# A change to a kernel

A Trainium2 kernel in raw Bass. Each change is traced through the code before it is run; then its result is given, and at the end why.

## The inputs

From the reference program:

~~~python
D_MODEL = 2048
BATCH = 1
SEQ = 256
DEPTH = 1
GRID_W = 64
CTX_LEN = 256
HEAD_DIM = 128
NA_HEADS = 8
RET_HEADS = 8
NA_WIDTH = NA_HEADS * HEAD_DIM
RET_WIDTH = RET_HEADS * HEAD_DIM
MIX_WIDTH = NA_WIDTH + RET_WIDTH
WIN_ROWS = 8
WIN_COLS = 16
RET_CHUNK = 128
ROPE_BASE = 10000.0
N_EXPERTS = 16
EXPERT_FF = 1024
CAPACITY_FACTOR = 2
N_MOD = 6
EPS = 1e-6
NEG_INF = -1e30
KV_COLS = 2 * NA_WIDTH + 2 * RET_WIDTH
IN_COLS = KV_COLS + NA_WIDTH + 2 * RET_WIDTH
LAT_SPLITS = (NA_WIDTH, 2 * NA_WIDTH, 2 * NA_WIDTH + RET_WIDTH, KV_COLS, KV_COLS + NA_WIDTH, KV_COLS + NA_WIDTH + RET_WIDTH)
CTX_KV_SPLITS = (NA_WIDTH, 2 * NA_WIDTH, 2 * NA_WIDTH + RET_WIDTH)
CTX_Q_SPLITS = (NA_WIDTH, NA_WIDTH + RET_WIDTH)
kernel_name = 'hybrid_natten_retention_ecmoe_dit_block'
_drawn_inputs = setup_inputs
def setup_inputs(seed: int = 0) -> dict:
    key = jax.random.key(seed)
    ks = jax.random.split(key, 24)
    f32 = jnp.float32
    def nrm(k, shape, scale):
        return jax.random.normal(k, shape, f32) * scale
    gamma0 = 1.0 - 2.0 ** (-5.0 - jnp.arange(RET_HEADS, dtype=f32))
    decay_logit = jnp.log(gamma0) - jnp.log1p(-gamma0)
    return {
        'x': nrm(ks[0], (BATCH, SEQ, D_MODEL), 1.0),
        'c': nrm(ks[1], (BATCH, D_MODEL), 1.0),
        'ctx': nrm(ks[2], (BATCH, CTX_LEN, D_MODEL), 1.0),
        'c_ctx': nrm(ks[3], (D_MODEL,), 1.0),
        'w_mod': nrm(ks[4], (DEPTH, D_MODEL, N_MOD * D_MODEL), 0.5 * D_MODEL ** -0.5),
        'b_mod': nrm(ks[5], (DEPTH, N_MOD * D_MODEL), 0.02),
        'norm_mix_w': 1.0 + nrm(ks[6], (DEPTH, D_MODEL), 0.02),
        'norm_ffn_w': 1.0 + nrm(ks[7], (DEPTH, D_MODEL), 0.02),
        'w_in': nrm(ks[8], (DEPTH, D_MODEL, IN_COLS), D_MODEL ** -0.5),
        'na_rpb': nrm(ks[9], (DEPTH, NA_HEADS, 2 * WIN_ROWS - 1, 2 * WIN_COLS - 1), 0.1),
        'ret_decay_fwd': decay_logit[None] + nrm(ks[10], (DEPTH, RET_HEADS), 0.1),
        'ret_decay_bwd': decay_logit[None] + nrm(ks[11], (DEPTH, RET_HEADS), 0.1),
        'ret_gn_w': 1.0 + nrm(ks[12], (DEPTH, RET_WIDTH), 0.02),
        'w_out': nrm(ks[13], (DEPTH, MIX_WIDTH, D_MODEL), MIX_WIDTH ** -0.5),
        'w_router': nrm(ks[14], (DEPTH, D_MODEL, N_EXPERTS), D_MODEL ** -0.5),
        'w_gate': nrm(ks[15], (DEPTH, N_EXPERTS, D_MODEL, EXPERT_FF), D_MODEL ** -0.5),
        'w_up': nrm(ks[16], (DEPTH, N_EXPERTS, D_MODEL, EXPERT_FF), D_MODEL ** -0.5),
        'w_down': nrm(ks[17], (DEPTH, N_EXPERTS, EXPERT_FF, D_MODEL), EXPERT_FF ** -0.5),
        'final_norm_w': 1.0 + nrm(ks[18], (D_MODEL,), 0.02),
    }
def setup_inputs(seed=0):
    import zlib
    import numpy as np
    out = dict(_drawn_inputs(seed))
    spreads = {}
    factors = {'b_mod': 3.121,
     'norm_mix_w': 8.0,
     'norm_ffn_w': 8.0,
     'na_rpb': 25.631,
     'ret_gn_w': 8.0,
     'final_norm_w': 8.061}
    for name, (base, spread) in spreads.items():
        noise = np.random.default_rng([zlib.crc32(name.encode()), seed]).standard_normal(out[name].shape)
        drawn = base * np.exp(spread * noise) if base else spread * noise
        out[name] = __import__('jax').numpy.asarray(drawn.astype(out[name].dtype))
    for name, factor in factors.items():
        out[name] = (out[name] * factor).astype(out[name].dtype)
    return out
~~~

## The kernel

This version passes the check below. Parts that the changes do not touch are left out, as marked.

~~~python
from contextlib import ExitStack
import concourse.bass as bass
import numpy as np
from concourse import mybir
F32 = mybir.dt.float32
F32R = mybir.dt.float32r
BF16 = mybir.dt.bfloat16
ALU = mybir.AluOpType
ACT = mybir.ActivationFunctionType
AX_X = mybir.AxisListType.X
P = 128
D = 2048
KC = D // P
SEQ = 256
# ... lines 15 to 19 left out
E = 16
FF = 1024
CAP = 32
FC = FF // P
COL = {"kn": 0, "vn": 1024, "kr": 2048, "vr": 3072, "qn": 4096, "qr": 5120, "gr": 6144}
BLOCKS = [(kind, g) for fam in (("kn", "qn", "vn"), ("kr", "qr", "vr", "gr")) for g in range(2) for kind in fam]
NB = len(BLOCKS)
NO = D // 512
MOD_BEFORE = 8
# ... lines 29 to 84 left out
def host_constants():
# ... lines 86 to 90 left out
    ident = np.eye(P)
# ... lines 92 to 100 left out
    stack = np.tile(np.eye(CAP), (4, 1))
# ... lines 102 to 105 left out
    spread = np.concatenate([np.tile(ident[:, 32 * e:32 * e + 32], (1, 4)) for e in range(4)], 1)
# ... lines 107 to 118 left out
def build(nc, x, x_cols, cond, w_mod_a, w_mod_b, b_row, w_in, rpb, w_out,
# ... lines 120 to 123 left out
    ring = at("ring", 0, [8, 2048])
# ... lines 125 to 140 left out
    h2n = at("h2n", 112, [2, D])
# ... lines 142 to 144 left out
    gup = at("gup", 144, [4, 512])
    sgate = at("sgate", 152, [FC, CAP])
    hT = at("hT", 153, [FC, CAP])
# ... lines 148 to 152 left out
    yy = at("yy", 160, [4, 512])
    spare = at("spare", 160, [4096])
    tmp = at("tmp", 172, [4, 512])
    tg = at("tg", 176, [SEQ])
    oha = at("oha", 177, [2, P])
    pb = at("pb", 180, [2, 512])
    gcur = at("gcur", 180, [SEQ])
    spread = at("spread", 181, [4, P])
# ... lines 161 to 168 left out
    fwb = at("fwb", 190, [D])
# ... lines 170 to 178 left out
    ones = more("ones", [P])
# ... lines 180 to 186 left out
    ss = more("ss", [8])
    rs = more("rs", [8])
# ... lines 189 to 196 left out
    ident = small[:, 0:128]
# ... lines 198 to 200 left out
    stack = small[:, 672:704]
# ... lines 202 to 221 left out
    bank = [es.enter_context(nc.psum_tensor(f"bank{i}", [P, 512], F32)) for i in range(8)]
    def sem(name):
        return es.enter_context(nc.semaphore(name))
# ... lines 225 to 235 left out
    out_done = sem("out_done")
# ... lines 237 to 259 left out
    shift_in, shift_pe = sem("shift_in"), sem("shift_pe")
    r_pe, r_dve, r_act = sem("r_pe"), sem("r_dve"), sem("r_act")
    lg_pe, lg_copied = sem("lg_pe"), sem("lg_copied")
    og_ok, og_pe, tg_ok = sem("og_ok"), sem("og_pe"), sem("tg_ok")
    down_begun = sem("down_begun")
    moe_used, gathered, xg_dve = sem("moe_used"), sem("gathered"), sem("xg_dve")
# ... lines 266 to 271 stand in the diff
    item_at = {it: n for n, it in enumerate(items)}
    slot, fill, fills, free_at = [], [], [0] * 12, [-99] * 12
    for n, item in enumerate(items):
        kind, b, q = item
        usable = [0, 1, 2, 3]
        if n < item_at["w", PAIRED, 0]:
# ... lines 278 to 297 left out
    before = {}
# ... lines 299 to 323 left out
    def slot_buf(s):
        return ring[:, s, :] if s < 8 else (ring_b if s < 10 else ring_c)[:, s % 2, :]
    def moe_item(g, ei, i):
        first = isinstance(g, int) and g == ei == 0
        if first and i == RING:
            return spare[:, :], spare_full, 16
        n = i if first and i < RING else i - 1
        d = moe_pairs[n % RING]
        return pair_buf(d), ring_full[2 * d], g * (16 * 8) + (fills[2 * d] + 16 * (2 * ei + n // RING + 1))
# ... lines 333 to 338 stand in the diff
    out_v = out[0].rearrange("(t p) d -> t p d", p=P)
    block = es.enter_context(nc.Block())
    @block.sync
    def _(sp):
        for j in range(4):
            sp.dma_start(xnT[:, 4 * j:4 * j + 4, :].rearrange("p k t -> p (k t)"), x_cols[j]).then_inc(tok_in[j], 16)
        for n, (kind, b, q) in enumerate(items):
            if fill[n] > 16:
                k0, b0, q0 = items[max(i for i in range(n) if slot[i] == slot[n])]
                if k0 == "mod" and b0 < MOD_BEFORE:
                    sp.wait_ge(mod_item_used, 4 * b0 + q0 + 1)
                elif k0 == "mod":
                    sp.wait_ge(mod_mac, KC * (b0 - MOD_BEFORE) + 2 * q0 + 2)
                else:
                    sp.wait_ge(lo_split, place(b0, 4 * q0 + 3) + 1)
            if kind == "mod" and b < MOD_BEFORE:
                src = w_mod_a[b, q]
            elif kind == "mod":
                src = w_mod_b[b - MOD_BEFORE, q]
            else:
                src = w_in[b, q] if b < NB else w_out[b - NB, q]
            sp.dma_start(slot_buf(slot[n]), src).then_inc(ring_full[slot[n]], 16)
        def expert_item(e, i, at_):
            d = moe_pairs[at_ % RING]
            src = (w_gate, w_up, w_down)[i // 4][bass.ds(e, 1), i % 4]
            sp.dma_start(pair_buf(d), src.rearrange("a p n -> (a p) n")).then_inc(ring_full[2 * d], 16)
        def last_down_item(j):
            s = 2 * moe_pairs[(7 + j // 2) % RING] + j % 2
            sp.dma_start(slot_buf(s), w_down_last[j]).then_inc(ring_full[s], 16)
        for i in range(RING):
            d = moe_pairs[i]
            if i == 0:
                sp.wait_ge(ret_out, 8)
                sp.wait_ge(ret_gated, 2)
            if d < 2:
                for s in (2 * d, 2 * d + 1):
                    _, b0, q0 = items[max(n for n in range(n_items) if slot[n] == s)]
                    sp.wait_ge(lo_split, place(b0, 4 * q0 + 3) + 1)
            if d == 4:
                sp.wait_ge(chunk_used, CHUNKS * (NB + NO))
            if d == 5:
                sp.wait_ge(r_pe, 1)
            expert_item(0, i, i)
        sp.wait_ge(h_sq, 2 * NO)
        sp.dma_start(spare[:, :], w_up[0, RING - 4]).then_inc(spare_full, 16)
        for n in range(RING + 1, 13):
            sp.wait_ge(moe_used, n - RING)
            expert_item(n // 12, n % 12, n - 1)
        with sp.Fori(0, E - 2) as e:
            for n in range(13, 25):
                sp.wait_ge(moe_used, e * 12 + (n - RING + 1))
                if n in (16, 20):
                    sp.sem_inc(down_begun, 1)
                expert_item(e + n // 12, n % 12, n - 1)
        for i in range(1, 8):
            sp.wait_ge(moe_used, 12 * (E - 1) + i - RING + 1)
            expert_item(E - 1, i, i - 1)
        for j in range(8):
# ... lines 397 to 410 stand in the diff
        def mod_item(i, q):
            if i >= 2 and q == 0:
                pe.wait_ge(mod_add, i - 1)
            wait_item(pe, ("mod", i, q))
            w = slot_buf(slot[item_at["mod", i, q]]).rearrange("p (k c) -> p k c", k=4)
            for quad in range(4):
                last = mm(bank[6 + i % 2][32 * quad:32 * quad + 32, :], csT[:, 4 * q + quad, :],
                          w[:, quad, :], start=q == 0, stop=q == 3)
            last.then_inc(mod_item_used, 1)
        def mod_sums(i):
            if i < MOD_BEFORE:
# ... lines 422 to 424 left out
                for j in range(4):
                    last = mm(bank[6 + i % 2][:, 2 * j:2 * j + 2], part[:, i % 2, P * j:P * j + P], sel, start=True, stop=True)
            else:
# ... lines 428 to 430 left out
                for half in range(2):
                    if (i - 4) // 2 in (2, 5):
                        quad = 2 * (i % 2) + half
                        last = mm(bank[7][32 * quad:32 * quad + 1, :], ones[:, 0:1], acc[:, 512 * half:512 * half + 512], start=True, stop=True)
                    else:
                        for i2 in range(4 * half, 4 * half + 4):
                            last = mm(bank[7][:, 2 * i2:2 * i2 + 2], acc[:, ffn_dims(i2)], ones[:, 0:2], start=True, stop=True)
            last.then_inc(mod_small, 1)
        def project(b, k, tiles=None):
# ... lines 440 to 447 left out
            for t in range(tiles_of(b)) if tiles is None else tiles:
# ... lines 449 to 451 left out
                cols = slice(P * t, P * t + P)
                if is_direct(b):
                    n = SEQ if BLOCKS[b][0] == "qn" else 2 * SEQ
                    to = ps[:, query_cols(b, t)] if BLOCKS[b][0] == "qn" else ps
                    shared = b == 1
                    mm(to, wh[:, cols], hi[:, k, 0:n], start=k == 0 and not (shared and t >= 2), stop=False)
                    mm(to, wl[:, cols], hi[:, k, 0:n], start=False, stop=False)
                    last = mm(to, wh[:, cols], lo[:, k, 0:n], start=False, stop=k == KC - 1 and not (shared and t < 2))
                else:
                    mm(ps, hi[:, k, cols], wh, start=k == 0, stop=False)
                    mm(ps, hi[:, k, cols], wl, start=False, stop=False)
                    last = mm(ps, lo[:, k, cols], wh, start=False, stop=k == KC - 1)
# ... lines 464 to 478 left out
        def na_scores(g, u):
# ... lines 480 to 486 left out
            mm(bank[4 + u % 2][:, :], qT[:, hh, P * qt:P * qt + P], kT[:, hh, :], start=True, stop=True).then_inc(na_score, 1)
# ... lines 488 to 495 left out
        def na_values(g, u):
# ... lines 497 to 504 left out
            for kt in range(4):
                last = mm(bank[7][:, 0:SEQ], vv[:, kt, P * (u // 2):P * (u // 2) + P], pT[:, (u // 2) % 2, kt, :],
                          start=kt == 0, stop=kt == 3)
            last.then_inc(na_out, 1)
        def ret_scores(g, hh):
# ... lines 510 to 515 left out
            for kt in range(4):
                last = mm(bank[4 + kt // 2][:, SEQ * (kt % 2):SEQ * (kt % 2) + SEQ], kT[:, hh, P * kt:P * kt + P],
                          qT[:, hh, :], start=True, stop=True)
            last.then_inc(ret_score, 1)
        def ret_values(g, hh):
# ... lines 521 to 529 left out
            for it in range(2):
                for kt in range(4):
                    last = mm(bank[6 + hh % 2][:, P * it:P * it + P], pT[:, hh % 2, kt, P * it:P * it + P],
                              vv[:, kt, P * hh:P * hh + P], start=kt == 0, stop=kt == 3)
            last.then_inc(ret_out, 1)
        def ret_turn(g):
            pe.wait_ge(ret_gated, g + 1)
            pe.wait_ge(mod_add, sums_by(10 + 4 * g, 8))
            for hh in range(4):
                for it in range(2):
                    last = nc.tensor.transpose(bank[6 + hh // 2][:, SEQ * (hh % 2) + P * it:SEQ * (hh % 2) + P * it + P],
                                               pb[:, it, P * hh:P * hh + P], ident)
            last.then_inc(ret_turned, 1)
        def row_on_all(m, quad, dst):
            return mm(dst, ones[32 * quad:32 * quad + 1, :], mrow[32 * quad:32 * quad + 1, m, :], start=True, stop=True)
        def token_sums(j):
            pe.wait_ge(folded, j + 1)
            for t in range(4):
                last = mm(bank[5][:, t:t + 1], stat[:, j, P * t:P * t + P], ones[:, 0:1], start=j == t == 0, stop=j == 3 and t == 3)
            last.then_inc(token_sq, 1)
# ... lines 550 to 558 stand in the diff
            token_sums(j)
            keep_clock(5 if j < 3 else 1)
        pe.wait_ge(c_act, 2)
        mod_item(0, 0)
        mod_item(0, 1)
        pe.wait_ge(diag_ok, 1)
        mm(bank[4][:, :], ones[:, :], diag, start=True, stop=True).then_inc(rstd_pe, 1)
        mod_item(0, 2)
        mod_item(0, 3)
        keep_clock(2)
        mod_sums(0)
        keep_clock(10)
# ... lines 571 to 583 left out
        def turn_stream(cb):
# ... lines 585 to 587 left out
            for t in range(2):
                pe.wait_ge(h_ready, 2 * cb + (2 if cb == NO - 1 else t + 1))
                for i in range(4):
                    k = 4 * cb + i
                    bk = bank[(0 if cb == NO - 1 else 6) + i // 2]
                    last = nc.tensor.transpose(bk[:, SEQ * (i % 2) + P * t:SEQ * (i % 2) + P * t + P],
                                               h[:, t, ffn_dims(k)], ident)
            last.then_inc(h_turned, 1)
        def router_chunks(j):
# ... lines 597 to 601 left out
            for quad in range(4):
                last = mm(bank[4][32 * quad:32 * quad + 32, 0:SEQ], wr_pad[:, 4 * j + quad, :], hTT[:, 4 * j + quad, :],
                          start=j == 0, stop=j == NO - 1)
            return last
        for b in range(PAIRED, NB + NO):
            for k in range(KC):
# ... lines 608 to 641 left out
                if b == NB + 1 and k == 9:
                    pe.wait_ge(shift_in, 1)
                    pe.wait_ge(ht_act, 1)
                    mm(bank[6][:, 0:E], ones[:, :], shift_sum, start=True, stop=True).then_inc(shift_pe, 1)
# ... lines 646 to 659 left out
        for t in range(2):
            last = nc.tensor.transpose(bank[0][0:E, P * t:P * t + P], aff[:, t, :], ident)
# ... lines 662 to 664 left out
        for cb in range(4):
            row_on_all(1, cb, bank[m5_bank[cb]][:, :]).then_inc(row_bc, 1)
        pe.wait_ge(r_dve, 3)
        for i in range(2):
            for t in range(2):
                last = nc.tensor.transpose(bank[1][:, E * (2 * i + t):E * (2 * i + t) + E],
                                           affT[0:16, 1 + i, P * t:P * t + P], ident[0:16, 0:16])
# ... lines 672 to 674 left out
        for t in range(2):
            srcs = [(ones_b, eq_b[:, 0, :])] * (t == 1) + [(tri_b, eq_b[:, t, :]), (ones_b, gt_b[:, 0, :]), (ones_b, gt_b[:, 1, :])]
            for i, (l, r) in enumerate(srcs):
                last = mm(bank[4][:, E * t:E * t + E], l[:, :], r, start=i == 0, stop=i == len(srcs) - 1)
        last.then_inc(r_pe, 1)
        pe.wait_ge(r_dve, 5)
        for t in range(2):
            srcs = [(ones_b, sel_b[:, 0, :])] * (t == 1) + [(tri_b, sel_b[:, t, :])]
            for i, (l, r) in enumerate(srcs):
                last = mm(bank[5][:, E * t:E * t + E], l[:, :], r, start=i == 0, stop=i == len(srcs) - 1)
        last.then_inc(r_pe, 1)
        def gather(g, j):
            for k in range(2 * j, 2 * j + 2):
                for t in range(2):
                    last = mm(bank[2 + j % 2][:, P * (k % 2):P * (k % 2) + P], h2n[:, t, ffn_dims(k)],
                              oh[:, t, bass.ds(g * P, P)], start=t == 0, stop=t == 1)
            last.then_inc(gathered, 1)
        def combine(g, ei, cb):
            pe.wait_ge(y_ok, g * 16 + (4 * ei + cb + 2))
            pe.wait_ge(comb_add, g * 32 + (8 * ei + max(2 * cb - 2, 1)))
            for t in range(2):
                mm((bank[cb] if t else bank[6 + cb % 2])[:, :], gcur[:, P * t:P * t + P], yy[:, cb, :],
                   start=True, stop=True).then_inc(comb, 1)
# ... lines 698 to 700 left out
        pe.sem_inc(summed, 1)
        pe.sem_inc(comb, 1)
        def down_rows(g, ei):
            for j in range(4):
# ... lines 705 to 707 left out
                for r in (2 * j, 2 * j + 1):
                    for cb in range(4):
                        quad = (r + cb) % 4
                        last = mm(bank[cb][32 * quad:32 * quad + 32, :], hT[:, r, :], w[:, r % 2, 512 * cb:512 * cb + 512],
                                  start=r < 4, stop=r >= 4)
                last.then_inc(moe_used, 1)
            for cb in range(4):
# ... lines 715 to 735 stand in the diff
                for j in range(4):
                    if ei == 0 and m == 0:
                        if j == 0:
                            gather(g, 0)
                            gather(g, 1)
                        for n in (2 * j, 2 * j + 1):
# ... lines 742 to 745 left out
                    buf, full, count = moe_item(g, ei, i)
                    pe.wait_ge(full, count)
                    w = buf.rearrange("p (k c) -> p k c", k=4)
                    for half in range(2):
                        for kk in range(4):
                            last = mm(bank[2 * m + half][32 * kk:32 * kk + 32, :],
# ... lines 752 to 772 stand in the diff
        pe.wait_ge(comb_add, 1)
        for ei in range(4):
            expert(0, ei, down_rows)
        with pe.Fori(1, 3) as g:
            pe.wait_ge(comb_add, g * 32 + 1)
            for ei in range(4):
                expert(g, ei, down_rows)
        pe.wait_ge(comb_add, 3 * 32 + 1)
        for ei in range(4):
            expert(3, ei, down_columns if ei == 3 else down_rows)
    @block.scalar
    def _(act):
        a = nc.scalar.activation
        links = [0]
        def link(ins):
            links[0] += 1
            ins.then_inc(act_link, 1)
            act.wait_ge(act_link, links[0])
# ... lines 791 to 793 left out
        a(psumm[:, 0:1], mhalf[:, 0:1], ACT.Silu)
        for j in range(4):
            act.wait_ge(tok_in[j], 16)
            a(sq[:, j, :], xnT[:, 4 * j:4 * j + 4, :].rearrange("p k t -> p (k t)"), ACT.Square).then_inc(squares, 1)
            if j == 1:
                act.wait_ge(cond_in, 16)
                for i in range(2):
                    a(csT[:, :, i], cin[:, i, :], ACT.Silu).then_inc(c_act, 1)
        def decay_logs():
            act.wait_ge(lg_dve, 1)
            link(a(lg[:, 1, :], lg[:, 0, :], ACT.Exp, scale=-1.0))
            a(lg[:, 2, :], lg[:, 1, :], ACT.Ln, bias=1.0).then_inc(lg_act, 1)
        def mod_part(i):
# ... lines 807 to 809 left out
            a(part[:, i % 2, :], bank[6 + i % 2][:, :], ACT.Copy).then_inc(part_act, 1)
        def split(b, k):
# ... lines 812 to 817 left out
            a(whl[:, cidx % (AHEAD + 1), 0, :], slot_buf(slot[n])[:, 512 * (k % 4):512 * (k % 4) + 512], ACT.Copy).then_inc(hi_split, 1)
        def evacuate(b):
            kind = BLOCKS[b][0][0]
            for t in range(0, tiles_of(b), 2):
                wait_projected(act, b, t)
                if is_direct(b):
                    if b >= 3:
                        act.wait_ge(na_score, 8)
                    if kind == "k":
                        a(kT[:, t, :], bank[bank_of(b, t)][:, :], ACT.Copy).then_inc(ev_act, 1)
                    else:
                        a(qT[:, t, :], bank[bank_of(b, t)][:, query_cols(b, t)], ACT.Copy, scale=SCALE).then_inc(ev_act, 1)
# ... lines 830 to 847 left out
                a(dst, bank[bank_of(b, t)][:, :], ACT.Copy).then_inc(ev_act, 1)
        def query_tile(b, t):
            act.wait_ge(kq_turned, n_kq[b] + t + 1)
            src = bank[6 + (n_kq[b] + t) % 2][:, :].rearrange("p (h n) -> p h n", h=4)
            a(qT[:, :, P * t:P * t + P], src, ACT.Copy, scale=SCALE).then_inc(kq_act, 1)
        def na_exponent(g, u):
            n = 8 * g + u
            act.wait_ge(na_biased, n + 1)
            a(pb[:, u % 2, :], pb[:, u % 2, :], ACT.Exp, bias=nmax[:, n % 4:n % 4 + 1],
              accum_out=psumm[:, n % 4:n % 4 + 1]).then_inc(na_exp, 1)
        def na_keep(g, u):
            act.wait_ge(na_turned, 8 * g + u + 1)
            src = bank[6][:, :].rearrange("p (k n) -> p k n", k=4)
            a(pT[:, (u // 2) % 2, :, P * (u % 2):P * (u % 2) + P], src, ACT.Copy).then_inc(na_pt, 1)
        def na_mixed(g, u):
            hn = 4 * g + u // 2
            act.wait_ge(na_out, hn + 1)
            a(mixT[:, hn, :], bank[7][:, 0:SEQ], ACT.Copy).then_inc(na_mix, 1)
# ... lines 866 to 874 left out
        def ret_keep(g, hh):
# ... lines 876 to 879 left out
            src = bank[6 + hh % 2][:, 0:SEQ].rearrange("p (t e) -> p t e", t=2)
            a(pb[:, :, P * hh:P * hh + P], src, ACT.Copy).then_inc(ret_kept, 1)
        def ret_mixed(g, half):
            act.wait_ge(ret_turned, g + 1)
            hn = 8 + 4 * g + 2 * half
            a(mixT[:, hn, :], bank[6 + half][:, 0:SEQ], ACT.Copy, scale=gnc[:, hn - 8:hn - 7]).then_inc(ret_mix_a, 1)
        def ahead(cidx):
            b, k = step_at(cidx)
            split(b, k)
            if b == 0:
# ... lines 890 to 895 left out
                a(uh[:, k, :], xnT[:, k, :], ACT.Copy).then_inc(uh_ok, 1)
            if b == NB:
# ... lines 898 to 906 left out
                a(mh[:, k, :], mixT[:, k, :], ACT.Copy).then_inc(mh_ok, 1)
        def keep_stream(cb):
# ... lines 909 to 911 left out
            a(hTT[:, 4 * cb:4 * cb + 2, :], bank[0 if cb == NO - 1 else 6][:, :].rearrange("p (k n) -> p k n", k=2),
              ACT.Copy).then_inc(ht_act, 1)
# ... lines 914 to 928 left out
        for b in range(PAIRED, NB + NO):
            prev = b - 1
            for k in range(KC):
# ... lines 932 to 963 left out
                if prev in RET_BLOCKS and k == 2:
                    act.wait_ge(ev_dve, n_even[prev] + 1)
                    act.wait_ge(ev_act, n_even[prev] + 1)
                    a(gg[:, :, :], gg[:, :, :], ACT.Silu).then_inc(gate_act, 1)
# ... lines 968 to 971 left out
                if b == NB + 1 and k == 5:
                    act.wait_ge(ret_turned, 2)
                    act.dma_start(spread[:, :, :], k_late[:, 0:512].rearrange("p (e m) -> p e m", e=4)).then_inc(late_in, 16)
                    act.dma_start(tri[:, :], k_late[:, 512:640]).then_inc(late_in, 16)
                if b >= NB and k == 9:
# ... lines 977 to 980 left out
                    a(part[:, cb % 2, :], bank[4 + cb % 2][:, :], ACT.Copy).then_inc(row_act, 1)
                if b > NB and k == 5:
                    keep_stream(b - NB - 1)
                if b > NB and k in (3, 4):
                    cb, t = b - 1 - NB, k - 3
                    act.wait_ge(h_ready, 2 * cb + t + 1)
                    a(tmp[:, t, :], h[:, t, 512 * cb:512 * cb + 512], ACT.Square,
                      accum_out=ss[:, 4 * t + cb:4 * t + cb + 1]).then_inc(h_sq, 1)
        for t in range(2):
            act.wait_ge(h_ready, 2 * NO - 1 + t)
            a(tmp[:, t, :], h[:, t, 1536:2048], ACT.Square, accum_out=ss[:, 4 * t + 3:4 * t + 4]).then_inc(h_sq, 1)
# ... lines 992 to 995 left out
        act.wait_ge(rstd_ok, 2)
        for t in range(2):
            a(h2n[:, t, :], h[:, t, :], ACT.Copy, scale=rs[:, t:t + 1]).then_inc(h2_act, 1)
        act.wait_ge(chunk_used, CHUNKS * (NB + NO))
        for cb in range(4):
            act.wait_ge(row_bc, NO + cb + 1)
# ... lines 1002 to 1029 stand in the diff
        links = [0]
        def link(ins):
            links[0] += 1
            ins.then_inc(dve_link, 1)
            dve.wait_ge(dve_link, links[0])
        for j in range(4):
            dve.wait_ge(squares, j + 1)
            link(v.tensor_tensor(sq[:, j, 0:1024], sq[:, j, 0:1024], sq[:, j, 1024:2048], ALU.add))
            v.tensor_tensor(stat[:, j, :], sq[:, j, 0:512], sq[:, j, 512:1024], ALU.add).then_inc(folded, 1)
        dve.wait_ge(token_sq, 4)
        v.tensor_scalar(rs[:, 4:8], bank[5][:, 0:4], 1.0 / D, EPS, ALU.mult, ALU.add).then_inc(mean_sq, 1)
        dve.wait_ge(consts_in, 16)
        dve.wait_ge(rstd_ok, 1)
        for t in range(4):
            last = v.tensor_scalar(diag[:, P * t:P * t + P], ident, rs[:, t:t + 1], None, ALU.mult)
# ... lines 1045 to 1048 left out
        def normalize(k):
            v.tensor_tensor(xnT[:, k, :], xnT[:, k, :], rstd_b, ALU.mult).then_inc(normed, 1)
        def decay_logs(last):
            if last:
                dve.wait_ge(lg_act, 1)
                link(v.tensor_scalar(lg[:, 0, :], decs, 0.0, None, ALU.min))
                v.tensor_tensor(lg[:, 3, :], lg[:, 0, :], lg[:, 2, :], ALU.subtract).then_inc(lg_dve, 1)
            else:
                link(v.tensor_scalar(lg[:, 3, :], decs, -1.0, None, ALU.mult))
                v.tensor_tensor(lg[:, 0, :], lg[:, 3, :], decs, ALU.max).then_inc(lg_dve, 1)
        def mod_finish(i):
# ... lines 1060 to 1067 left out
            elif m in (2, 5):
                if i == MOD_BEFORE:
                    dve.wait_ge(rows_in, 32)
                for half in range(2):
                    r = 32 * (2 * (i % 2) + half)
# ... lines 1073 to 1079 left out
        def mod_multiply(i, k):
# ... lines 1081 to 1089 left out
            else:
                dve.wait_ge(mod_mac, KC * (i - MOD_BEFORE) + k)
                ins = v.scalar_tensor_tensor(out=acc, in0=w, scalar=csT[:, k, 0:1], in1=acc, op0=ALU.mult, op1=ALU.add)
# ... lines 1093 to 1107 left out
        def evacuate(b):
            kind = BLOCKS[b][0][0]
            for t in range(1, tiles_of(b), 2):
                wait_projected(dve, b, t)
                if is_direct(b):
# ... lines 1113 to 1116 left out
                    else:
                        v.tensor_scalar(qT[:, t, :], bank[bank_of(b, t)][:, query_cols(b, t)], SCALE, None, ALU.mult).then_inc(ev_dve, 1)
# ... lines 1119 to 1134 left out
        def key_tile(b, t):
            dve.wait_ge(kq_turned, n_kq[b] + t + 1)
            src = bank[6 + (n_kq[b] + t) % 2][:, :].rearrange("p (h n) -> p h n", h=4)
            v.tensor_copy(kT[:, :, P * t:P * t + P], src).then_inc(kq_dve, 1)
        def na_bias(g, u):
# ... lines 1140 to 1151 left out
            v.tensor_scalar(nmax[:, n % 4:n % 4 + 1], prec[:, n % 4:n % 4 + 1], -1.0, None, ALU.mult).then_inc(na_biased, 1)
        def na_normal(g, u):
# ... lines 1154 to 1156 left out
            v.tensor_scalar(pb[:, u % 2, :], pb[:, u % 2, :], prec[:, n % 4:n % 4 + 1], None, ALU.mult).then_inc(na_norm, 1)
# ... lines 1158 to 1188 left out
        def ret_gate(g):
            dve.wait_ge(gate_act, g + 1)
            v.tensor_tensor(pb[:, :, :], pb[:, :, :], gg[:, :, :], ALU.mult).then_inc(ret_gated, 1)
        def ret_mixed(g, half):
            dve.wait_ge(ret_turned, g + 1)
            dve.wait_ge(ret_mix_a, 2 * g + half + 1)
            hn = 9 + 4 * g + 2 * half
            v.tensor_scalar(mixT[:, hn, :], bank[6 + half][:, SEQ:512], gnc[:, hn - 8:hn - 7], None, ALU.mult).then_inc(ret_mix_d, 1)
# ... lines 1197 to 1206 left out
        def keep_stream(cb):
            dve.wait_ge(h_turned, cb + 1)
            src = bank[1 if cb == NO - 1 else 7][:, :].rearrange("p (k n) -> p k n", k=2)
            v.tensor_copy(hTT[:, 4 * cb + 2:4 * cb + 4, :], src).then_inc(ht_dve, 1)
# ... lines 1211 to 1220 left out
        def ahead(cidx):
            b, k = step_at(cidx)
            if b == 0:
                dve.wait_ge(normed, k + 1)
                v.tensor_scalar(xnT[:, k, 0:SEQ], xnT[:, k, 0:SEQ], acol[:, 0, k:k + 1], modc[:, 0, k, 0:1],
                                ALU.mult, ALU.add).then_inc(u_aff, 1)
# ... lines 1227 to 1301 left out
        v.tensor_scalar(rs[:, 4:6], rs[:, 2:4], 1.0 / D, EPS, ALU.mult, ALU.add).then_inc(mean_sq, 1)
        keep_stream(NO - 1)
        dve.wait_ge(lg_pe, 1)
        v.tensor_copy(lpart[:, :], bank[4][:, 0:SEQ]).then_inc(lg_copied, 1)
# ... lines 1306 to 1314 left out
        v.tensor_tensor(aff[:, :, :], aff[:, :, :], rmax.unsqueeze(2).broadcast_to([P, 2, E]),
                        ALU.subtract).then_inc(r_dve, 1)
        dve.wait_ge(r_act, 1)
        link(v.tensor_reduce(rsum, aff[:, :, :], AX_X, ALU.add))
        link(v.reciprocal(rmax, rsum))
        v.tensor_tensor(aff[:, :, :], aff[:, :, :], rmax.unsqueeze(2).broadcast_to([P, 2, E]), ALU.mult).then_inc(r_dve, 1)
        dve.wait_ge(r_pe, 2)
        link(v.tensor_copy(affT[0:E, 0, :], bank[0][0:E, 0:SEQ]))
        for i in range(4):
            left = affT[0:E, 3 if i else 0, :]
            link(v.max(top8[0:E, 8 * i:8 * i + 8], left))
            if i < 3:
                link(v.match_replace(affT[0:E, 3, :], top8[0:E, 8 * i:8 * i + 8], left, -1.0))
        v.tensor_scalar(affT[0:E, 1, :], affT[0:E, 0, :], top8[0:E, 31:32], None, ALU.is_gt)
        v.tensor_scalar(affT[0:E, 2, :], affT[0:E, 0, :], top8[0:E, 31:32], None, ALU.is_equal).then_inc(r_dve, 1)
        dve.wait_ge(r_pe, 3)
        gts_ps = bank[1][:, 0:4 * E].rearrange("p (i t e) -> p i t e", i=2, t=2)
# ... lines 1332 to 1337 left out
        ps_t = bank[4][:, 0:2 * E].rearrange("p (t e) -> p t e", t=2)
        link(v.tensor_scalar(sels, ps_t, float(CAP), None, ALU.is_le))
        link(v.tensor_tensor(sels, sels, slotm, ALU.mult))
        link(v.tensor_tensor(sels, sels, gts, ALU.add))
        v.tensor_copy(sel_b, sels).then_inc(r_dve, 1)
        dve.wait_ge(r_pe, 5)
        ps_s = bank[5][:, 0:2 * E].rearrange("p (t e) -> p t e", t=2)
        link(v.tensor_tensor(slotm, ps_s, sels, ALU.mult))
        def one_hot(e0, n):
            for t in range(2):
                last = v.tensor_tensor(oh[:, t, CAP * e0:CAP * (e0 + n)].rearrange("p (e s) -> p e s", e=n),
                                       slotm[:, t, e0:e0 + n].unsqueeze(2).broadcast_to([P, n, CAP]),
                                       slots.unsqueeze(1).broadcast_to([P, n, CAP]), ALU.is_equal)
            last.then_inc(r_dve, 1)
        one_hot(0, 4)
        for credit in (y_ok, g_ok, hid_ok, comb_add):
            dve.sem_inc(credit, 1)
        one_hot(4, 12)
        def weighted(cb):
            v.tensor_tensor(yy[:, cb, :], bank[cb][:, :], m5[:, 512 * cb:512 * cb + 512], ALU.mult).then_inc(y_ok, 1)
        def scattered(g, ei, cb):
            for t in range(2):
                dve.wait_ge(comb, g * 32 + (8 * ei + 2 * cb + t + 2))
                hs = h[:, t, 512 * cb:512 * cb + 512]
                ps = bank[cb] if t else bank[6 + cb % 2]
                v.tensor_tensor(hs, hs, ps[:, :], ALU.add).then_inc(comb_add, 1)
        def down_rows(g, ei):
            dve.wait_ge(moe_used, g * 48 + (12 * ei + 12))
            for cb in range(4):
                weighted(cb)
# ... lines 1368 to 1379 stand in the diff
                for k in (2 * j, 2 * j + 1):
                    last = v.tensor_scalar(xg[:, k, :], bank[2 + j % 2][:, P * (k % 2):P * (k % 2) + P], a2[:, k:k + 1],
                                           modc[:, 2, k, 0:1], ALU.mult, ALU.add)
                last.then_inc(xg_dve, 1)
            for t in range(2):
                last = v.tensor_tensor(oha[:, t, :].rearrange("p (e s) -> p e s", e=4),
                                       oh[:, t, bass.ds(g * P, P)].rearrange("p (e s) -> p e s", e=4),
# ... lines 1387 to 1400 stand in the diff
            down(g, ei)
        with dve.Fori(0, 3) as g:
            tokens_of(g)
            for ei in range(4):
                expert(g, ei, down_rows)
# ... lines 1406 to 1424 stand in the diff
        links = [0]
        def link(ins):
            links[0] += 1
            ins.then_inc(pool_link, 1)
            pool.wait_ge(pool_link, links[0])
        gp.memset(csT[:, :, :], 0.0).then_inc(pool_init, 1)
        gp.memset(ones[:, :], 1.0).then_inc(pool_init, 1)
# ... lines 1432 to 1434 left out
        gp.tensor_tensor(rs[:, 0:4], rs[:, 4:8], mhalf[:, 0:4], ALU.pow).then_inc(rstd_ok, 1)
        def rope(b, t):
# ... lines 1437 to 1439 left out
            tv = tmp[:, t, :].rearrange("p (h a f e) -> p h a f e", h=4, a=2, f=2)
            rv = ropet[:, :].rearrange("p (h a f e) -> p h a f e", h=4, a=2, f=2)
            sv = sinT[:, t, :].rearrange("p (a f e) -> p a f e", a=2, f=2)
            for f in range(2):
                swapped = gp.tensor_tensor(rv[:, :, :, f], tv[:, :, :, 1 - f],
                                           sv[:, :, f].unsqueeze(1).broadcast_to([P, 4, 2, 32]), ALU.mult)
            link(swapped)
            link(gp.tensor_tensor(tmp[:, t, :].rearrange("p (h d) -> p h d", h=4),
                                  tmp[:, t, :].rearrange("p (h d) -> p h d", h=4),
                                  cosT[:, t, :].unsqueeze(1).broadcast_to([P, 4, P]), ALU.mult))
            gp.tensor_tensor(tmp[:, t, :], tmp[:, t, :], ropet[:, :], ALU.add).then_inc(roped, 1)
        def mask(n):
# ... lines 1452 to 1459 left out
            link(gp.tensor_tensor(wmask[:, n % 2, 1, :], gfb[:, 0, 256:640], gfb[:, 1, 0:384], ALU.add))
            gp.tensor_tensor(gfb[:, 0, 0:384], gfb[:, 0, 0:384], decay[:, 1280:1664], ALU.mult)
            link(gp.tensor_tensor(gfb[:, 1, 256:640], gfb[:, 1, 256:640], decay[:, 1664:2048], ALU.mult))
# ... lines 1463 to 1475 left out
        gp.tensor_tensor(rs[:, 0:2], rs[:, 4:6], mhalf[:, 0:2], ALU.pow).then_inc(rstd_ok, 1)
        pool.wait_ge(fw_in, 16)
        pool.wait_ge(gathered, 32)
        for i in range(6):
            cb, t = i // 2, i % 2
            pool.wait_ge(comb_add, E * 8 - 8 + i + 2)
            cs = slice(512 * cb, 512 * cb + 512)
            gp.tensor_tensor(h2n[:, t, cs], h[:, t, cs], fwb[:, cs], ALU.mult).then_inc(f_pre, 1)
        pool.wait_ge(f_mean, 1)
        gp.tensor_tensor(rs[:, 0:2], rs[:, 4:6], mhalf[:, 0:2], ALU.pow).then_inc(f_rstd, 1)
    es.close()
def kernel(**inputs):
# ... lines 1488 to 1492 left out
    def tiles(a, lead):
        n, rows, width = a.shape
        a = a.reshape(n, rows // P, P, width).transpose(0, 2, 1, 3)
        return np.ascontiguousarray(a).reshape(*lead, P, 2048)
    def wide_items(w):
        w = np.asarray(w)[0]
        return w.reshape(E, 4, -1, P, w.shape[2]).transpose(0, 1, 3, 2, 4).reshape(E, 4, P, 4096)
    consts = host_constants()
    w_mod, w_in, w_out = (np.asarray(inputs[n])[0] for n in ("w_mod", "w_in", "w_out"))
    b_mod = np.asarray(inputs["b_mod"]).reshape(6, D)
    mine = lambda a, n: np.broadcast_to(np.asarray(a).reshape(1, n), (P, n))
    router = np.asarray(inputs["w_router"])[0].reshape(KC, P, E).transpose(1, 0, 2).reshape(P, KC * E)
    small = [consts["small"], cols(inputs["norm_mix_w"]), cols(inputs["norm_ffn_w"]), cols(inputs["ret_gn_w"]),
             cols(b_mod[0]), cols(b_mod[1]), cols(b_mod[3]), cols(b_mod[4]),
             mine(inputs["ret_decay_fwd"], 8), mine(inputs["ret_decay_bwd"], 8), router]
    last_down = np.asarray(inputs["w_down"])[0, E - 1]
    tokens = np.concatenate([np.asarray(inputs["x"])[0], np.asarray(inputs["ctx"])[0]], 0)
    arrays = {
        "x": inputs["x"], "x_cols": tokens.T.reshape(4, 4, P, 512).transpose(0, 2, 1, 3).reshape(4, P, 2048),
        "cond": np.concatenate([cols(inputs["c"]), cols(inputs["c_ctx"])], 1),
        "w_mod_a": tiles(np.stack([np.concatenate([w_mod[512 * q:512 * q + 512, D * m + 256 * i:D * m + 256 * i + 256] for m in range(2)], 1)
                                   for i in range(MOD_BEFORE) for q in range(4)]), (MOD_BEFORE, 4)),
        "w_mod_b": tiles(np.stack([w_mod[256 * q:256 * q + 256, 1024 * i:1024 * i + 1024]
                                   for i in range(4, 12) for q in range(8)]), (8, 8)),
        "b_row": np.ascontiguousarray(b_mod[[2, 5]].reshape(2, 4, 512)),
        "w_in": tiles(np.stack([w_in[512 * q:512 * q + 512, COL[kind] + 512 * g:COL[kind] + 512 * g + 512]
                                for kind, g in BLOCKS for q in range(4)]), (NB, 4)),
# ... lines 1520 to 1527 stand in the diff
    feeds, args = {}, []
    for name, a in arrays.items():
        a = np.ascontiguousarray(a)
        feeds[f"in_{name}"] = a
        args.append(nc.dram_tensor(f"in_{name}", a.shape, mybir.dt.from_np(a.dtype), kind="ExternalInput").ap())
    args.append(nc.dram_tensor("out_0", (1, SEQ, D), F32, kind="ExternalOutput").ap())
# ... lines 1534 to 1536 left out
~~~

## The check

Each version is built for the chip and then run in the instruction-level simulator with its race detector on. The run must end, and the outputs must be finite and agree with the reference within bounds. A version can fail by a data race, a semaphore race, a deadlock, NaN or inf, wrong values, a read of memory that it has not written, or a refusal by the build. The simulator fills memory that was never written with NaN and refuses most reads of bytes that still belong to an earlier tile. The race detector takes semaphore waits and drains, with what follows from them, as order. Queue order serves between TensorE's matmuls and transposes, except in the row-tile case below; on another engine it does not order a compute instruction's write after an earlier compute instruction's read, whatever the distance. It also counts as data races, when nothing orders them, two engines on one PSUM bank and 32-partition quadrant, reads included; two matmuls from different row tiles of one tiling mode into one bank and quadrant; and two Pool instructions in which different Q7 cores both read or both write the same 16 partitions, the cores being counted from each operand's start partition. A wait on an engine's compute instruction covers its earlier compute instructions. Most reads of SBUF or PSUM bytes last written under another tensor's name are refused, padding included.

## Change 1, to the kernel above

~~~diff
--- before.py
+++ after.py
@@ -266,6 +266,7 @@
     gu_act, gu_dve, summed, silu_ok, hid_ok = sem("gu_act"), sem("gu_dve"), sem("summed"), sem("silu_ok"), sem("hid_ok")
     g_pe, g_ok, y_ok, comb, comb_add = sem("g_pe"), sem("g_ok"), sem("y_ok"), sem("comb"), sem("comb_add")
     f_pre, f_out_a = sem("f_pre"), sem("f_out_a")
+    gate_sum = sem("gate_sum")
     f_sq_a, f_mean, f_rstd, f_out = sem("f_sq_a"), sem("f_mean"), sem("f_rstd"), sem("f_out")
     items = stream_items()
     n_items = len(items)
@@ -333,6 +334,8 @@
     def pair_buf(d):
         both = ring[:, 2 * d:2 * d + 2, :] if d < 4 else (ring_b if d == 4 else ring_c)[:, :, :]
         return both.rearrange("p s c -> p (s c)")
+    last_bank = (bank[7], bank[0])
+    OUT_PIECES = ((1, 0, 512), (1, 512, 1280), (1, 1280, D), (0, 1024, D))
     def mod_acc(i):
         return (tmp[:, 0:2, :] if i == ASIDE else part[:, :, :]).rearrange("p a n -> p (a n)")
     x_v = x[0].rearrange("(t p) d -> t p d", p=P)
@@ -397,14 +400,10 @@
             if j % 2 == 0:
                 sp.wait_ge(moe_used, 12 * (E - 1) + 8 + j // 2 - RING + 1)
             last_down_item(j)
-        for i, (t, half) in enumerate(((1, 0), (0, 0), (1, 1), (0, 1))):
-            cs = slice(1024 * half, 1024 * half + 1024)
-            if i == 1:
-                sp.wait_ge(f_out_a, 1)
-            else:
-                sp.wait_ge(f_out, max(i, 1))
-            sp.dma_start(out_v[t][:, cs], h2n[:, t, cs]).then_inc(out_done, 16)
-        sp.wait_ge(out_done, 64)
+        for i, (t, c0, c1) in enumerate(OUT_PIECES):
+            sp.wait_ge(f_out, i + 1)
+            sp.dma_start(out_v[t][:, c0:c1], h2n[:, t, c0:c1]).then_inc(out_done, 16)
+        sp.wait_ge(out_done, 16 * (len(OUT_PIECES) + 1))
     @block.tensor
     def _(pe):
         mm = nc.tensor.matmul
@@ -550,9 +549,9 @@
         def pair(k):
             for b in range(PAIRED):
                 project(b, k)
-        def keep_clock(n):
+        def keep_clock(n, b=3):
             for _ in range(n):
-                mm(bank[3][:, 0:P], ones[:, :], ones[:, :], start=True, stop=True)
+                mm(bank[b][:, 0:P], ones[:, :], ones[:, :], start=True, stop=True)
         pe.wait_ge(pool_init, 2)
         keep_clock(18)
         for j in range(4):
@@ -715,21 +714,33 @@
                 combine(g, ei, cb)
         def down_columns(g, ei):
             for j in range(8):
-                half, r = j // 4, j % 4
+                cb, r = j // 2, j % 2
                 s = 2 * moe_pairs[(7 + j // 2) % RING] + j % 2
                 pe.wait_ge(ring_full[s], 16 * 8 * g + fills[s] + 16 * (2 * ei + 2) if j % 2 == 0 else fills[s] + 16)
-                w = slot_buf(s).rearrange("p (k c) -> p k c", k=2)
-                for n in range(2):
-                    for kk in range(2):
-                        quad = 2 * ((r + n) % 2) + kk
-                        last = mm(bank[2 * half + n][32 * quad:32 * quad + 32, :], hT[:, 2 * r + kk, :],
-                                  w[:, kk, 512 * n:512 * n + 512], start=r < 2, stop=r >= 2)
+                w = slot_buf(s).rearrange("p (k c) -> p k c", k=4)
+                for kk in range(4):
+                    last = mm(bank[cb][32 * kk:32 * kk + 32, :], hT[:, 4 * r + kk, :], w[:, kk, :],
+                              start=r == 0, stop=r == 1)
                 last.then_inc(moe_used, 1)
-                if j in (5, 6):
-                    combine(g, ei, j - 5)
-            combine(g, ei, 2)
-            combine(g, ei, 3)
+                if r == 0 and cb:
+                    combine(g, ei, cb - 1)
+                if j == 6:
+                    pe.wait_ge(comb_add, g * 32 + (8 * ei + 4))
+                    for t in range(2):
+                        mm(last_bank[t][:, :], ident, h[:, t, 1536:D], start=True, stop=False)
+            pe.wait_ge(y_ok, g * 16 + (4 * ei + 5))
+            for t in range(2):
+                mm(last_bank[t][:, :], gcur[:, P * t:P * t + P], yy[:, 3, :], start=False, stop=True).then_inc(comb, 1)
+        def spread_gates(g, ei):
+            pe.wait_ge(g_ok, g * 4 + (ei + 1))
+            mm(bank[5][:, 0:SEQ], spread[:, ei, :], tg[:, :], start=True, stop=True).then_inc(g_pe, 1)
+        def sum_quads(first, end):
+            for i in range(first, end):
+                last = mm(bank[4][:, CAP * i:CAP * i + CAP], gup[:, i // 4, P * (i % 4):P * (i % 4) + P], stack,
+                          start=True, stop=True)
+            return last
         def expert(g, ei, down):
+            final = isinstance(g, int) and g == ei == 3
             if ei:
                 pe.wait_ge(comb_add, g * 32 + (8 * ei + 1))
             for m in range(2):
@@ -752,21 +763,27 @@
                                       xg[:, 4 * j + kk, CAP * ei:CAP * ei + CAP],
                                       w[:, kk, 512 * half:512 * half + 512], start=j == 0, stop=j == 3)
                     last.then_inc(moe_used, 1)
-            pe.wait_ge(g_ok, g * 4 + (ei + 1))
+                    if final and 1 <= i < 7:
+                        keep_clock(10 if i != 4 else 4, 7)
+                    if final and i == 4:
+                        spread_gates(g, ei)
+                        pe.wait_ge(gu_act, g * 8 + (2 * ei + 1))
+                        pe.wait_ge(gu_dve, g * 8 + (2 * ei + 1))
+                        pe.wait_ge(hid_ok, g * 4 + (ei + 1))
+                        sum_quads(0, 8).then_inc(gate_sum, 1)
             if ei == 0:
+                pe.wait_ge(g_ok, g * 4 + (ei + 1))
                 pe.wait_ge(og_ok, g + 1)
                 for t in range(2):
                     last = nc.tensor.transpose(bank[5][:, SEQ + P * t:SEQ + P * t + P], oha[:, t, :], ident)
                 last.then_inc(og_pe, 1)
                 pe.wait_ge(tg_ok, g + 1)
-            mm(bank[5][:, 0:SEQ], spread[:, ei, :], tg[:, :], start=True, stop=True).then_inc(g_pe, 1)
+            if not final:
+                spread_gates(g, ei)
             pe.wait_ge(gu_act, g * 8 + (2 * ei + 2))
             pe.wait_ge(gu_dve, g * 8 + (2 * ei + 2))
             pe.wait_ge(hid_ok, g * 4 + (ei + 1))
-            for i in range(16):
-                last = mm(bank[4][:, CAP * i:CAP * i + CAP], gup[:, i // 4, P * (i % 4):P * (i % 4) + P], stack,
-                          start=True, stop=True)
-            last.then_inc(summed, 1)
+            sum_quads(8 if final else 0, 16).then_inc(summed, 1)
             pe.wait_ge(hid_ok, g * 4 + (ei + 2))
             pe.wait_ge(g_ok, g * 4 + (ei + 2))
             down(g, ei)
@@ -1002,28 +1019,46 @@
             a(m5[:, 512 * cb:512 * cb + 512], bank[m5_bank[cb]][:, :], ACT.Copy).then_inc(row_act, 1)
         act.wait_ge(r_pe, 1)
         act.dma_start(fwb[:, :], fw.partition_broadcast(P)).then_inc(fw_in, 16)
-        with act.Fori(0, 4) as g:
+        def keep_half(g, ei, m):
+            act.wait_ge(moe_used, g * 48 + (12 * ei + 4 * m + 4))
+            if m == 0:
+                act.wait_ge(summed, g * 4 + (ei + 1))
+            a(gup[:, 2 * m, :], bank[2 * m][:, :], ACT.Copy).then_inc(gu_act, 1)
+        def gate_silu(g, ei):
+            act.wait_ge(hid_ok, g * 4 + (ei + 1))
+            a(sgate[:, :, :], bank[4][:, 0:SEQ].rearrange("p (f n) -> p f n", f=FC), ACT.Silu).then_inc(silu_ok, 1)
+        def group(g):
             act.wait_ge(og_pe, g + 1)
             a(tg[:, :], bank[5][:, SEQ:2 * SEQ], ACT.Copy).then_inc(tg_ok, 1)
             for ei in range(4):
-                for m in range(2):
-                    act.wait_ge(moe_used, g * 48 + (12 * ei + 4 * m + 4))
-                    if m == 0:
-                        act.wait_ge(summed, g * 4 + (ei + 1))
-                    a(gup[:, 2 * m, :], bank[2 * m][:, :], ACT.Copy).then_inc(gu_act, 1)
-                act.wait_ge(summed, g * 4 + (ei + 2))
-                act.wait_ge(hid_ok, g * 4 + (ei + 1))
-                a(sgate[:, :, :], bank[4][:, 0:SEQ].rearrange("p (f n) -> p f n", f=FC), ACT.Silu).then_inc(silu_ok, 1)
+                keep_half(g, ei, 0)
+                if isinstance(g, int) and g == ei == 3:
+                    act.wait_ge(gate_sum, 1)
+                    gate_silu(g, ei)
+                    keep_half(g, ei, 1)
+                else:
+                    keep_half(g, ei, 1)
+                    act.wait_ge(summed, g * 4 + (ei + 2))
+                    gate_silu(g, ei)
+        with act.Fori(0, 3) as g:
+            group(g)
+        group(3)
         for i in range(8):
             cb, t = i // 2, i % 2
-            act.wait_ge(comb_add, E * 8 - 8 + i + 2)
-            a(ring[:, 0, 512 * t:512 * t + 512], h[:, t, 512 * cb:512 * cb + 512], ACT.Square,
-              accum_out=ss[:, 4 * t + cb:4 * t + cb + 1]).then_inc(f_sq_a, 1)
+            if cb == 3:
+                act.wait_ge(comb, E * 8 - 8 + i + 2)
+                src = last_bank[t][:, :]
+            else:
+                act.wait_ge(comb_add, E * 8 - 8 + i + 2)
+                src = h[:, t, 512 * cb:512 * cb + 512]
+            a(tmp[:, t, :], src, ACT.Square, accum_out=ss[:, 4 * t + cb:4 * t + cb + 1]).then_inc(f_sq_a, 1)
             if i >= 1:
                 act.wait_ge(f_sq_a, i)
         act.wait_ge(f_pre, 6)
         act.wait_ge(f_rstd, 1)
         a(h2n[:, 0, 0:1024], h2n[:, 0, 0:1024], ACT.Copy, scale=rs[:, 0:1]).then_inc(f_out_a, 1)
+        act.wait_ge(f_out_a, 1)
+        act.dma_start(out_v[0][:, 0:1024], h2n[:, 0, 0:1024]).then_inc(out_done, 16)
     @block.vector
     def _(dve):
         v = nc.vector
@@ -1368,12 +1403,11 @@
             for cb in range(4):
                 scattered(g, ei, cb)
         def down_columns(g, ei):
-            for half in range(2):
-                dve.wait_ge(moe_used, g * 48 + (12 * ei + 4 * half + 12))
-                weighted(2 * half)
-                weighted(2 * half + 1)
-                scattered(g, ei, 2 * half)
-                scattered(g, ei, 2 * half + 1)
+            for cb in range(4):
+                dve.wait_ge(moe_used, g * 48 + (12 * ei + 2 * cb + 10))
+                weighted(cb)
+                if cb < 3:
+                    scattered(g, ei, cb)
         def tokens_of(g):
             for j in range(8):
                 dve.wait_ge(gathered, g * 8 + (j + 1))
@@ -1387,14 +1421,21 @@
                                        aff[:, t, bass.ds(g * 4, 4)].unsqueeze(2).broadcast_to([P, 4, CAP]), ALU.mult)
             last.then_inc(og_ok, 1)
         def expert(g, ei, down):
-            for m in range(2):
+            def keep_half(m):
                 dve.wait_ge(moe_used, g * 48 + (12 * ei + 4 * m + 4))
                 if m == 0:
                     dve.wait_ge(summed, g * 4 + (ei + 1))
                 v.tensor_copy(gup[:, 2 * m + 1, :], bank[2 * m + 1][:, :]).then_inc(gu_dve, 1)
+            final = isinstance(g, int) and g == ei == 3
+            keep_half(0)
+            if not final:
+                keep_half(1)
             dve.wait_ge(g_pe, g * 4 + (ei + 1))
             dve.wait_ge(comb, g * 32 + (8 * ei + 1))
             v.tensor_copy(gcur[:, :], bank[5][:, 0:SEQ]).then_inc(g_ok, 1)
+            if final:
+                keep_half(1)
+                dve.wait_ge(summed, g * 4 + (ei + 2))
             dve.wait_ge(silu_ok, g * 4 + (ei + 1))
             v.tensor_tensor(hT[:, :, :], sgate[:, :, :], bank[4][:, SEQ:512].rearrange("p (f n) -> p f n", f=FC),
                             ALU.mult).then_inc(hid_ok, 1)
@@ -1406,19 +1447,19 @@
         tokens_of(3)
         for ei in range(4):
             expert(3, ei, down_columns if ei == 3 else down_rows)
-        dve.wait_ge(comb_add, E * 8 + 1)
         dve.wait_ge(fw_in, 16)
         dve.wait_ge(gathered, 32)
         for t in range(2):
-            link(v.tensor_tensor(h2n[:, t, 1536:2048], h[:, t, 1536:2048], fwb[:, 1536:2048], ALU.mult))
+            dve.wait_ge(comb, E * 8 + t)
+            last = v.tensor_tensor(h2n[:, t, 1536:D], last_bank[t][:, :], fwb[:, 1536:D], ALU.mult)
+        link(last)
         dve.wait_ge(f_sq_a, 8)
         link(v.tensor_reduce(rs[:, 2:4], ss[:, :].rearrange("p (t c) -> p t c", t=2), AX_X, ALU.add))
         v.tensor_scalar(rs[:, 4:6], rs[:, 2:4], 1.0 / D, EPS, ALU.mult, ALU.add).then_inc(f_mean, 1)
         dve.wait_ge(f_pre, 6)
         dve.wait_ge(f_rstd, 1)
-        for t, half in ((1, 0), (1, 1), (0, 1)):
-            cs = slice(1024 * half, 1024 * half + 1024)
-            v.tensor_scalar(h2n[:, t, cs], h2n[:, t, cs], rs[:, t:t + 1], None, ALU.mult).then_inc(f_out, 1)
+        for t, c0, c1 in OUT_PIECES:
+            v.tensor_scalar(h2n[:, t, c0:c1], h2n[:, t, c0:c1], rs[:, t:t + 1], None, ALU.mult).then_inc(f_out, 1)
     @block.gpsimd
     def _(pool):
         gp = nc.gpsimd
@@ -1520,8 +1561,8 @@
         "rpb": window_bias(np.asarray(inputs["na_rpb"])[0]),
         "w_out": tiles(np.stack([w_out[512 * q:512 * q + 512, 512 * j:512 * j + 512] for j in range(NO) for q in range(4)]), (NO, 4)),
         "w_gate": wide_items(inputs["w_gate"]), "w_up": wide_items(inputs["w_up"]), "w_down": wide_items(inputs["w_down"]),
-        "w_down_last": tiles(np.stack([last_down[256 * r:256 * r + 256, 1024 * j:1024 * j + 1024]
-                                       for j in range(2) for r in range(4)]), (8,)), "fw": inputs["final_norm_w"],
+        "w_down_last": tiles(np.stack([last_down[512 * r:512 * r + 512, 512 * j:512 * j + 512]
+                                       for j in range(4) for r in range(2)]), (8,)), "fw": inputs["final_norm_w"],
         "k_decay": consts["decay"], "k_small": np.concatenate(small, 1), "k_late": consts["late"],
     }
     nc = bacc.Bacc("TRN2", target_bir_lowering=False, num_devices=1)
~~~

### Trace

1. Hunks in order, no judgement.
 - New semaphore `gate_sum`.
 - `last_bank = (bank[7], bank[0])`; `OUT_PIECES` lists four parts of the output.
 - SP sends four pieces on `f_out` and waits for `out_done` at 80.
 - `keep_clock` takes a bank number.
 - PE `down_columns` goes column block by column block (cb = j // 2, r = j % 2). For cb 3, `h` is added in PSUM through `ident` into banks 7 and 0. `spread_gates` and `sum_quads` are split out. In the last expert, half the sums come early (bank 4) and filler matmuls go to bank 7.
 - ACT: `keep_half`, `gate_silu`, group 3 peeled off, final squares into `tmp` with cb 3 read from `last_bank`, and its own output DMA.
 - DVE: `down_columns` in four blocks with no `scattered` for cb 3; reordered last expert; h2n columns 1536:D from `last_bank`; four output scalings.
 - Host: `w_down_last` tiled as 512 x 512.

2. Output counts. `f_out` rises to 1, 2, 3, 4 as DVE finishes each piece of `OUT_PIECES`, and SP waits for `i + 1`. The pieces cover t=1 in 0:512, 512:1280 and 1280:2048, and t=0 in 1024:2048. ACT covers t=0 in 0:1024 and waits for its own `f_out_a` before its DMA. `out_done` receives 4 x 16 from SP and 16 from ACT, making 80 = 16 * (4 + 1). This closes.

3. Down weights. Item j holds rows 512r and columns 512cb, with j = 2cb + r in both the host stack and the PE loop. `tiles` lays 512 rows out as k=4 by 512 columns. `hT[:, 4 * r + kk, :]` with `w[:, kk, :]` matches. Quadrant kk of bank cb accumulates over r=0 (start) and r=1 (stop). `gcur` then sums the four quadrants, as before. DVE waits for `12 * ei + 2 * cb + 10`: eight gate/up items plus 2cb + 2 down items. Values and counts close.

4. Early gate sum, g=3, ei=3. Can it deadlock? PE issues item i=4, then `spread_gates` waits for `g_ok` 16: one credit plus 15 earlier copies. It then waits for `gu_act` 31 and `gu_dve` 31: 24 + 6 + 1, reached by `keep_half` of m=0, which needs `moe_used` 184 and `summed` 16 (credit plus 15). `hid_ok` 16 is also met. So `gate_sum` reaches 1. ACT does `gate_silu`, then `keep_half` m=1. DVE copies `gcur` on `g_pe` 16 and `comb` 121 (1 + 120), then does `keep_half(1)`. PE waits for 32 on both `gu` semaphores and issues `sum_quads(8, 16)`, giving `summed` 17, for which DVE waits. No cycle.

5. Bank 4 in that order. Does ACT's silu read meet the second PE write? ACT's `gu_act` increment to 32 comes from a compute instruction after `gate_silu`, and a wait on an engine's compute instruction covers its earlier compute instructions, so PE's `gu_act` wait at 32 orders it. DVE's read of bank 4 waits for both `silu_ok` and `summed` 17. `sum_quads(0, 8)` reads only `gup[:, 0]` and `gup[:, 1]`, both written at m=0, and fills columns 0 to 255, the silu input. The second half's `start=True` clears bits, not data, as the Trainium skill's PSUM page says, and nothing accumulates later. Closed.

6. Filler in bank 7. `keep_clock(10, 7)` runs at i=1..6 of the last expert. Could DVE still read bank 7 from expert 2's combine of cb 3? The expert begins with `pe.wait_ge(comb_add, g * 32 + (8 * ei + 1))` = 121, which is 1 + 96 + 24, all adds done. Closed.

7. Combines in `down_columns`. j=2 runs `combine(0)` into banks 6 and 0, j=4 runs `combine(1)` into 7 and 1, and j=6 runs `combine(2)` into 6 and 2. The last waits for `comb_add` 96 + 24 + 2 = 122, so bank 6's first reader is done. The ident matmuls wait for 124 = 1 + 120 + 3: adds (cb0,t0), (cb0,t1), (cb1,t0). These are the readers of banks 6, 0 and 7, so `last_bank` is free. `h[:, t, 1536:D]` was last written by expert 2, covered by 121. j=7 writes only bank 3, so the open groups in banks 7 and 0 are not disturbed. The finish waits for `y_ok` 48 + 12 + 5 = 65, the credit plus 64. Its matmuls without start add to bits set by the ident matmuls. Accumulation closes.

8. `comb` ends as follows: credit 1 + 120 + 6 = 127 after `combine(2)`, then 128 for bank 7 and 129 for bank 0.
 - ACT, i=6: `act.wait_ge(comb, E * 8 - 8 + i + 2)` = 128, then Square reads `last_bank[0]`, bank 7. i=7: 129, bank 0.
 - DVE, t=0: `dve.wait_ge(comb, E * 8 + t)` = 128, then `v.tensor_tensor(h2n[:, t, 1536:D], last_bank[t][:, :], ...)` reads bank 7. t=1: 129, bank 0.
 Each read is properly ordered after its matmul.

9. Is anything ordering the ACT read against the DVE read of the same bank? ACT's waits near it are `comb` and its own `f_sq_a`; the latest DVE event it has waited for is `comb_add` 127 (i=5), from the cb=2 `scattered`, before DVE's `last_bank` reads. DVE's waits before its reads are `fw_in`, `gathered` and `comb`; `fw_in` comes from a DMA that ACT issued long before. DVE's `dve.wait_ge(f_sq_a, 8)` stands after `link(last)`, so after both reads. Neither direction is ordered. Both engines read all 128 partitions of bank 7, then of bank 0. The Trainium skill's PSUM page says ScalarE and VectorE on one bank and quadrant collide, reads against reads included, and the check counts that as a data race. Elsewhere such pairs are chained: `ret_mixed` on DVE waits for `ret_mix_a`, and the hT multiply waits for `silu_ok`. Here there is no such chain, and the same semaphore value releases both readers. This is a fault on every schedule for an order-based detector.

10. Remaining places. `tmp[:, 0:2, :]` lies at 172 to 176 KiB and overlaps the end of `spare`, whose PE reads finished many waits earlier; `tg` starts at 176 and is not touched. Pool's last `comb_add` wait is 127 (i=5), exactly the adds of cb 0 to 2, so dropping the cb 3 adds leaves no unmet wait. DVE's h2n columns 1536:D are disjoint from Pool's 0:1536, and PE's gather reads of h2n are covered by `gathered` 32. `link(last)` covers both multiplies. VectorE takes a single PSUM tensor input there, which is legal.

11. Weighing: counts, values and the accumulation trace through cleanly. The one fault is the unordered ScalarE and VectorE reads of banks 7 and 0 after `comb` 128 and 129. It lies near the end of the kernel, but nothing earlier was found failing. The forecast is a data race, reported as a PSUM bank conflict.

Verdict before the run: it fails with a data race (chance of passing: 4 in 100).

### Result

The version failed with a data race.

~~~text
PsumBankConflict: PSUM bank conflict (core 0): Activation READ(bank7) and the earlier DVE READ(bank7) both use PSUM bank 7, partitions 0-31, and nothing orders them: the earlier instruction is DVE instruction #1146 and engine Activation is only synchronized with DVE instructions through #1145.
Prior Instruction I-10007 : DVE TensorTensor wait:S[comb]>=128 out=[dt.float32@h2n_66_set+1536:[[4096, 128], [1, 512]]] in=[dt.float32@bank7_set:[[512, 128], [1, 512]], dt.float32@fwb_94_set+1536:[[2048, 128], [1, 512]]] op=AluOpType.mult 
Current Instruction I-7875 : ACT Activation wait:S[comb]>=128 out=[dt.float32@tmp_80_set:[[2048, 128], [1, 512]], dt.float32@ss_105_set+3:[[8, 128], [1, 1]]] in=[dt.float32@bank7_set:[[512, 128], [1, 512]], 0, 1, 0] func=ActivationFunctionType.Square  update:S[f_sq_a]++1
~~~

## Trying a fix

Step 9 found this fault. The message's DVE TensorTensor, I-10007, and ACT Square, I-7875, both read `bank7` after `comb` 128, with no order between them. Bank 0 has the same gap at 129. DVE must wait for each Square, `f_sq_a` 7 and 8.

~~~diff
--- before.py
+++ after.py
@@ -1452,4 +1452,5 @@
         for t in range(2):
             dve.wait_ge(comb, E * 8 + t)
+            dve.wait_ge(f_sq_a, 7 + t)
             last = v.tensor_tensor(h2n[:, t, 1536:D], last_bank[t][:, :], fwb[:, 1536:D], ALU.mult)
         link(last)
~~~

Square i raises `f_sq_a` to i + 1, so 7 and 8 mark the reads of banks 7 and 0. ACT needs no DVE event later than the `weighted(3)` behind `comb` 129, so no cycle arises. Increment 8 follows increment 7 on one engine, as in other waits here. The later wait for 8 merely becomes redundant. The remaining risk is the tail, not yet run: the output scalings, the DMAs and the values, whose counts close. Chance of passing: 92 in 100.

The patched version passed the check.

The pass bears out that waiting for `f_sq_a` 7 and 8 orders both pairs of reads; the message named bank 7 alone, and the gap at bank 0 is read from the code. The patched version was not run on a chip. It gives up the overlap of the two engines' reads within one bank and keeps the change whole. "DVE must wait" is too strong: ACT waiting for DVE would also give order. "ACT needs no DVE event later" holds for its Squares; its `f_rstd` wait follows DVE's `f_mean`.

## Why change 1 failed

The deciding rule, two engines on one bank and quadrant with reads included, is in the check's text and on the Trainium skill's PSUM page. The kernel before the change read `h` in SBUF in both places, so no bank was shared.

On a chip (not run) one count releases both readers, and the PSUM page measures ScalarE-read with VectorE-read as an error with wrong data.

The trace in hindsight. The forecast was right, and by the real cause: steps 8 and 9 decided it.

Step 9 is false in one detail, "the latest DVE event it has waited for is `comb_add` 127 (i=5)". ACT's `comb` 128 also follows PE's wait for `y_ok` 65, so it covers `weighted(3)`, likely the message's #1145. The next DVE read, #1146, stays uncovered.

Step 6 says "`keep_clock(10, 7)` runs at i=1..6"; at i=4 the count is 4. Its ordering argument stands.

The recounts of `comb_add` 121, 122 and 124, `y_ok` 65 and `summed` 17 hold. The patched version keeps those lines, and its pass agrees with the conclusions of steps 2 to 7 in the simulator only.

To carry over. When a change moves an operand from SBUF to PSUM, check that any two engines' accesses to one bank and 32-partition quadrant, reads included and at whatever columns, are ordered, directly or through other waits. Two readers that wait for the same matmul semaphore are ordered after the matmul, but not against each other.
